# Two-layer model: convolution, stick-breaking and gated linear attention, feed-forward, expert layers

A Trainium2 kernel in raw Bass, and a series of changes to it. Each change is traced through the code, then its result is given.

The kernel runs two layers of a mixer with three branches (a 31-tap convolution, stick-breaking attention and gated linear attention), a gated feed-forward after layer 0 and routed experts after layer 1. Weight units stream by DMA through a ring of six `raw` slots and all but the `ada` units are split into a high and a low part, and the TensorEngine multiplies these parts into PSUM banks that the Scalar and Vector engines read. Each engine runs its own instruction stream, and most of the mixer's side work hangs on `hook(layer, i)`, which places it between weight units. Activations live at fixed offsets of one SBUF arena whose areas are reused. Ordering across engines comes only from hand-placed semaphores such as `bank_read`, `conv_done` and `pool_taps`.

## The inputs

The reference program's inputs, by name, type and shape:

~~~text
x: float32 [1, 256, 1024]
c: float32 [1, 1024]
ada_w: float32 [2, 1024, 6144]
ada_b: float32 [2, 6144]
mix_pre_g: float32 [2, 1024]
mix_post_g: float32 [2, 1024]
ffn_pre_g: float32 [2, 1024]
ffn_post_g: float32 [2, 1024]
w_in: float32 [2, 1024, 7696]
gla_a2: float32 [2, 16, 512]
gla_a_b: float32 [2, 512]
conv_dw: float32 [2, 31, 512]
conv_dw_b: float32 [2, 512]
conv_ln_g: float32 [2, 512]
conv_ln_b: float32 [2, 512]
gla_norm_g: float32 [2, 512]
w_conv_out: float32 [2, 512, 1024]
w_sb_out: float32 [2, 512, 1024]
w_gla_out: float32 [2, 512, 1024]
w_o: float32 [2, 1024, 1024]
ffn_w_gate: float32 [1, 1024, 2816]
ffn_w_up: float32 [1, 1024, 2816]
ffn_w_down: float32 [1, 2816, 1024]
router_w: float32 [1, 1024, 8]
moe_w_gate: float32 [1, 8, 1024, 3584]
moe_w_up: float32 [1, 8, 1024, 3584]
moe_w_down: float32 [1, 8, 3584, 1024]
~~~

## The kernel

This version passes the check below. Parts that the changes do not touch are left out, as marked.

~~~python
from contextlib import ExitStack
import concourse.bass as bass
import numpy as np
from concourse import mybir
F32 = mybir.dt.float32
F32R = mybir.dt.float32r
I32 = mybir.dt.int32
U32 = mybir.dt.uint32
ALU = mybir.AluOpType
ACT = mybir.ActivationFunctionType
P = 128
D = 1024
T = 256
DEPTH = 2
KC = D // P
CONV = 512
TAPS = 31
SB_HEADS, SB_DH = 8, 64
GLA_HEADS, GLA_D = 4, 128
CH = 64
RANK = 16
D_FF = 2816
N_EXP = 8
D_FFE = 3584
EPS = 1e-6
WORDS = 2048
RAW = 6
SPLIT = 2
LAG = 2
WBANKS = 3
FT = D_FFE // 512
EU = 6 * FT
Z_UNITS = 18
G_UNITS = 12
PAIRS = D_FF // 256
O_SB = 2 * CONV
O_GLA = O_SB + 3 * 512
O_LR = O_GLA + 4 * 512
O_GATES = O_LR + RANK
# ... lines 40 to 47 left out
def plan():
    units = [("ada", 0, 0, k) for k in range(KC)]
    for layer in range(DEPTH):
        later = [("ada", 0, g, k) for g in (1, 2) for k in range(KC)] if layer == 0 else []
        for u in range(Z_UNITS + G_UNITS):
            units.append(("z", layer, u, 0))
            if later and (u < 9 or u % 2):
                units.append(later.pop(0))
        units += [("out", layer, b, h) for b in (1, 0, 2) for h in range(2)]
        units += [("wo", layer, q, 0) for q in range(4)]
        if layer == 0:
            later = [("ada", 1, g, k) for g in range(3) for k in range(KC)]
            for t in range(PAIRS + 1):
                if t < PAIRS:
                    units += [("gate", 0, t, 0)] + later[:1] + [("up", 0, t, 0)] + later[1:2]
                    later = later[2:]
                if t:
                    units += [("down", 0, t - 1, 0)] + later[:1]
                    later = later[1:]
    return units
PLAN = plan()
N_UNITS = len(PLAN)
W_UNITS = [u for u in PLAN if u[0] != "ada"]
N_W = len(W_UNITS)
POS = {u: n for n, u in enumerate(PLAN)}
WPOS = {u: n for n, u in enumerate(W_UNITS)}
def ahead(i, n):
    if i < 3:
        return [i]
    return [j for j in ((i, i + 1) if i == 3 else (i + 1,)) if j < n]
def slots():
    slot, freed, last = {}, {}, [-1] * 4
    for w, u in enumerate(W_UNITS):
        if u[0] == "z" and u[2] < 28:
            own = (0, 1, 2)
            if u[2] == 0:
                last[2] = w - 1
        elif u[0] in ("z", "out"):
            own = (0, 1)
        else:
            own = (0, 1, 3)
            if u[:1] + u[2:3] == ("wo", 0):
                last[3] = w - 1
        slot[u] = min(own, key=lambda i: last[i])
        freed[u] = last[slot[u]] + 1
        last[slot[u]] = w
    return slot, freed
SLOT, FREED = slots()
MOE_SLOTS = [SLOT[u] for u in W_UNITS[-3:]]
assert len(set(MOE_SLOTS)) == 3
VECS = {}
_at = 0
for _name, _n in (("mix_pre_g", 8), ("mix_post_g", 8), ("ffn_pre_g", 8), ("ffn_post_g", 8),
                  ("ada_b", 48), ("gla_a_b", 4), ("conv_dw_b", 4), ("conv_ln_g", 4),
                  ("conv_ln_b", 4), ("gla_norm_g", 4), ("conv_dw", 4 * TAPS)):
    VECS[_name] = (_at, _n)
    _at += _n
V_LAYER = _at
N_VEC = DEPTH * V_LAYER + KC
A_X = 0
A_H = A_X + 2048
A_GATES = A_H + 2048
A_Y = A_GATES + 6144
YW = TAPS - 1 + T
A_SQ = A_Y + 4 * YW
A_SK = A_SQ + 1024
A_SV = A_SK + 1024
A_GQ = A_SV + 1024
A_GK = A_GQ + 1024
A_GV = A_GK + 1024
A_GG = A_GV + 1024
A_ST = A_GG + 1024
A_CONST = A_ST + 2048
C_ID, C_ONES, C_LNEG, C_NEG = (A_CONST + P * i for i in range(4))
C_RS = A_CONST + 4 * P
C_RT = C_RS + T
C_MOD = C_RT + T
C_VEC = C_MOD + DEPTH * 80
C_COND = C_VEC + N_VEC
C_DEC = C_COND + KC
C_EPS = C_DEC + 16
A_END = C_EPS + 8
def program(nc, x_t, vecs, glr_w, a2, router, stream, experts, out_t):
    with ExitStack() as ctx:
        def sb(name, shape, dt=F32):
            return ctx.enter_context(nc.sbuf_tensor(name, shape, dt))
        def sem(name):
            return ctx.enter_context(nc.semaphore(name))
# ... lines 136 to 143 left out
        bank = [ctx.enter_context(nc.psum_tensor(f"bank{i}", [P, 512], F32)) for i in range(8)]
        WB = bank[0:3]
        Z = bank[3:5]
        O = bank[5:7]
        M = bank[7]
# ... lines 149 to 156 left out
        def split_area(at, *dims):
            n = int(np.prod(dims))
            if len(dims) == 1:
                return acts[:, at:at + n]
            return acts[:, at:at + n].rearrange("p (a b) -> p a b", a=dims[0])
        def f32(ap):
            return ap.bitcast(F32)
# ... lines 164 to 173 left out
        glr = area(A_GATES + 4096 + 640, T)
        ypad = area(A_Y, 4, YW)
        sq, sk, sv = area(A_SQ, 4, T), area(A_SK, 4, T), area(A_SV, 2, 512)
        gq, gk, gv, gg = area(A_GQ, 4, T), area(A_GK, 4, T), area(A_GV, 2, 512), area(A_GG, 4, T)
        conv_acc, conv_tmp = area(A_H, 4, T), area(A_H + 1024, 4, T)
        sig = area(A_ST, 2, T)
        stick_e = [area(A_ST + 512 * i, 2, T) for i in range(2)]
# ... lines 181 to 191 left out
        def mod(layer, i):
            at = C_MOD + 80 * layer + 8 * i
            return ar[:, at:at + 8]
        SH_M, SC_M, G_M, SH_F, SC_F, G_F, A_M, P_M, A_F, P_F = range(10)
        def vec(layer, name):
            at, n = VECS[name]
            at += C_VEC + V_LAYER * layer
            return ar[:, at:at + n]
# ... lines 200 to 206 left out
        def bcast(row, n):
            return row.unsqueeze(1).to_broadcast([P, n, T])
# ... lines 209 to 231 left out
        def flat(buffer):
            return buffer.rearrange("p a b -> p (a b)")[:, 0:384]
        SCATTER = (bank[2], bank[3], bank[7], bank[4])
        FB = Z + O
        ADA_TURN = (3, 6, 9)
# ... lines 237 to 252 left out
                                                  sem("stick_sp_ready"), sem("stick_sp_masked"))
        arg_ready, att_ready, att_masked, o_ready = (sem("stick_arg_ready"), sem("stick_att_ready"),
                                                     sem("stick_att_masked"), sem("stick_o_ready"))
        o_split = sem("stick_o_split")
        la_ready, la_read, soft_ready = sem("log_a_ready"), sem("log_a_read"), sem("softplus_ready")
        cum_ready, exp_ready, dec_ready = sem("cumulated"), sem("exponentials_ready"), sem("decayed_ready")
        ke_ready, sc_ready, ke_copied, sc_copied = (sem("k_end_turned"), sem("gla_scores_ready"),
                                                    sem("k_end_copied"), sem("gla_scores_copied"))
        sc_masked, ds_ready, st_ready = sem("gla_scores_masked"), sem("d_state_ready"), sem("states_ready")
        go_ready, go_copied, gs_ready = sem("gla_o_ready"), sem("gla_o_copied"), sem("gla_sums_ready")
        gr_ready = sem("gla_roots_ready")
        conv_done, mean_ready, mean_copied, centred = (sem("conv_done"), sem("conv_mean_ready"),
                                                       sem("conv_mean_copied"), sem("conv_centred"))
        cv_squared, var_ready, cv_root, cv_scaled = (sem("conv_squared"), sem("conv_var_ready"),
                                                   sem("conv_root_ready"), sem("conv_scaled"))
        cv_silu, gg_silu, gates_ready = sem("conv_silu_ready"), sem("gg_silu_ready"), sem("gates_ready")
        a_split, c_split, s_split = sem("conv_split"), sem("gla_split"), sem("merged_split")
        merged_pair, merged_hi = sem("merged_pair"), sem("merged_high")
        y_copied, x_updated = sem("y_copied"), sem("x_updated")
        ff_split, down_copied = sem("ffn_split"), sem("ffn_down_copied")
        stored = sem("output_stored")
        conv_taps, pool_taps, scans = sem("conv_taps"), sem("pool_conv_taps"), sem("scans")
        pool_products = sem("pool_conv_products")
        htok_turned, htok_copied = sem("h_turned"), sem("h_tok_copied")
        logits_done, gap_ready, exp_done = sem("logits_done"), sem("logit_gap_ready"), sem("router_exp_done")
        routed, counted, list_ready = sem("routed"), sem("tokens_counted"), sem("overflow_list_ready")
        moe_consts = sem("moe_constants_written")
        sel_ready, sel_turned = sem("selection_ready"), sem("selection_turned")
        gathered, xe_hi_done, xe_split = sem("gathered"), sem("expert_input_high"), sem("expert_input_split")
        silu_done, act_done, turned = sem("silu_done"), sem("act_done"), sem("act_turned")
        ae_hi_done, ae_split = sem("act_high"), sem("act_split")
        ye_copied, scattered, moe_added = sem("expert_y_copied"), sem("scattered"), sem("moe_added")
        sel_zeroed, sel_w_ready = sem("selection_zeroed"), sem("weighted_selection_ready")
        block = ctx.enter_context(nc.Block())
        def mixer_units(layer):
            return [u for u in W_UNITS if u[1] == layer and u[0] in ("z", "out", "wo")]
        def mixer_place(u):
            return mixer_units(u[1]).index(u)
        BANKS = {}
# ... lines 292 to 303 left out
        FFN_UNITS = [u for u in W_UNITS if u[0] in ("gate", "up", "down")]
        def two(ap):
            return ap.rearrange("p (a b) -> p a b", a=2)
        def wait_read(eng, u):
            for b, before in BANKS[u]:
                eng.wait_ge(bank_read[b], before + 1)
        def moe_unit(step, k, rounds=0):
            n, w = N_UNITS + k, N_W + k
            landed = step * (16 * EU // RAW) + rounds * 16 + 16 * (n // RAW + 1)
            return n % RAW, landed, MOE_SLOTS[k % 3], step * EU + rounds * RAW + w
# ... lines 314 to 323 left out
        def _(sp):
            def load(n, value, src):
                sp.wait_ge(released, value)
                sp.dma_start(raw[:, n % RAW, :], src).then_inc(loaded[n % RAW], 16)
            sp.dma_start(ar[:, C_VEC:C_VEC + N_VEC], vecs).then_inc(vec_loaded, 16)
            for n in range(RAW):
# ... lines 330 to 339 left out
            def expert_step(step, expert):
                with sp.Fori(0, EU // RAW) as q:
                    for s in range(RAW):
                        load(N_UNITS + s, step * EU + q * RAW + (N_UNITS + s - RAW + 1),
                             experts[bass.ds(expert * EU + q * RAW + s, 1), :, :].rearrange(
                                 "a p n -> p (a n)"))
            with sp.Fori(0, N_EXP) as g:
                expert_step(g, g)
            over_steps(sp, expert_step)
            sp.wait_ge(x_updated, 2 * DEPTH * KC)
            sp.dma_start(out_t, x).then_inc(stored, 16)
            sp.wait_ge(stored, 16)
        @block.gpsimd
        def _(pool):
            pool.memset(neg, -1.0).then_inc(consts, 1)
            pool.memset(ones, 1.0).then_inc(consts, 1)
            pool.memset(ar[:, C_EPS:C_EPS + 8], EPS).then_inc(consts, 1)
            pool.wait_ge(consts, 3)
            pool.affine_select(l_neg, neg, [[-1, P]], ALU.is_ge, 0.0, 0, 1).then_inc(consts, 1)
            pool.affine_select(ident, ones, [[-1, P]], ALU.is_equal, 0.0, 0, 1).then_inc(consts, 1)
            products = [0]
            def taps(layer, k0, k1):
                for k in range(k0, k1):
                    w = vec(layer, "conv_dw")[:, TAPS * 3 + k:TAPS * 3 + k + 1]
                    src, acc, product = ypad[:, 3, k:k + T], conv_acc[:, 3, :], conv_tmp[:, k % 2, :]
                    if k == 0:
                        pool.tensor_scalar(acc, src, w, vec(layer, "conv_dw_b")[:, 3:4],
                                           ALU.mult, ALU.add).then_inc(pool_taps, 1)
                        continue
                    if k > 1:
                        pool.wait_ge(pool_taps, TAPS * layer + k - 1)
                    pool.tensor_scalar(product, src, w, None, ALU.mult).then_inc(pool_products, 1)
                    products[0] += 1
                    pool.wait_ge(pool_products, products[0])
                    pool.wait_ge(pool_taps, TAPS * layer + k)
                    pool.tensor_tensor(acc, acc, product, ALU.add).then_inc(pool_taps, 1)
            for layer in range(DEPTH):
                if layer:
                    pool.wait_ge(ada_reduced, 6)
                    pool.wait_ge(ff_split, PAIRS)
                pool.dma_start(wglr, glr_w[layer]).then_inc(lr_loaded, 16)
                pool.dma_start(a2_sb[0:RANK, :], a2[layer]).then_inc(lr_loaded, 16)
                pool.memset(ypad[:, :, 0:TAPS - 1], 0.0).then_inc(pad_zeroed, 1)
                wait_read(pool, ("z", layer, 3, 0))
                taps(layer, 0, 20)
                for i in range(SB_HEADS + 1):
                    if i < SB_HEADS:
                        s = stick_s[i % 2][:, :, 0:P]
                        pool.wait_ge(sp_ready, layer * SB_HEADS + i + 1)
                        pool.affine_select(s, s, [[0, 2], [1, P]], ALU.is_gt, 0.0, 0, -1).then_inc(sp_masked, 1)
                    if i:
                        e = stick_e[(i - 1) % 2][:, :, 0:P]
                        pool.wait_ge(att_ready, layer * SB_HEADS + i)
                        pool.affine_select(e, e, [[0, 2], [1, P]], ALU.is_gt, 0.0, 0, -1).then_inc(att_masked, 1)
                taps(layer, 20, TAPS)
                pool.wait_ge(sc_copied, 2 * (layer + 1))
                both = area(A_GQ, 8, P)
# ... lines 397 to 405 left out
        def _(act):
            steps, norms = [0], [0]
            def link(ins):
                steps[0] += 1
                ins.then_inc(act_step, 1)
                act.wait_ge(act_step, steps[0])
            def write_hi(u):
                slot = POS[u] % RAW
                act.wait_ge(loaded[slot], 16 * (POS[u] // RAW + 1))
                if FREED[u]:
                    act.wait_ge(consumed, FREED[u])
                act.activation(w_hi[SLOT[u]], raw[:, slot, :], ACT.Copy).then_inc(hi_written, 1)
            def root(to, sums, n, done):
                act.activation(to, sums, ACT.Sqrt, bias=eps, scale=1.0 / n).then_inc(done, 1)
            def norm(sums=M):
                norms[0] += 1
                act.wait_ge(norm_sum, norms[0])
                root(rt, sums[:, 0:T], D, norm_root)
            def norm_x(updates):
                for q in range(4):
                    if updates:
                        act.wait_ge(x_updated, KC * (updates - 1) + 2 * q + 2)
                    act.activation(squares[:, 2 * q:2 * q + 2, :], x[:, 2 * q:2 * q + 2, :],
                                   ACT.Square).then_inc(norm_squares, 1)
                norm()
            def shift(layer, b, count, split_too=True):
                for c in range(KC):
                    act.wait_ge(h_scaled, KC * (count - 1) + c + 1)
                    bias = mod(layer, b)[:, c:c + 1]
                    if split_too:
                        act.activation(h_hi[:, c, :], hf[:, c, :], ACT.Identity, bias=bias)
                    act.activation(hf[:, c, :], hf[:, c, :], ACT.Identity, bias=bias).then_inc(h_ready, 1)
            def merged_high(layer, half):
                for q in (2 * half, 2 * half + 1):
                    act.wait_ge(merged_pair, 4 * layer + q + 1)
                    act.activation(h_hi[:, 2 * q:2 * q + 2, :], merged[:, 2 * q:2 * q + 2, :],
                                   ACT.Copy).then_inc(merged_hi, 1)
            def copy_unit(u, to, func=ACT.Copy, scale=1.0):
                act.wait_ge(consumed, WPOS[u] + 1)
                b = BANKS[u][0][0]
                act.activation(to, two(bank[b]), func, scale=scale).then_inc(bank_read[b], 1)
            neg_b = area(C_DEC, 16)[:, 0:4]
            def evacuate(layer, i, u):
# ... lines 449 to 456 left out
                elif u[0] == "z" and 10 <= i < Z_UNITS:
                    part, h = divmod(i - 10, 2)
                    to = gv[:, :, 256 * h:256 * h + 256] if part == 2 else \
                        (gq, gk, None, gg)[part][:, 2 * h:2 * h + 2, :]
                    copy_unit(u, to, scale=GLA_D ** -0.5 if part == 0 else 1.0)
                elif u[0] == "z" and i >= Z_UNITS:
# ... lines 463 to 487 left out
            def stick_att(layer, hh):
                act.wait_ge(arg_ready, layer * SB_HEADS + hh + 1)
                act.activation(flat(stick_e[hh % 2]), Z[hh % 2][:, 0:384], ACT.Exp).then_inc(att_ready, 1)
            def log_a(layer, half):
# ... lines 492 to 494 left out
                for k in range(2):
                    h = 2 * half + k
                    act.activation(cum[:, h, :], M[:, T * k:T * k + T], ACT.Abs,
                                   bias=vec(layer, "gla_a_b")[:, h:h + 1]).then_inc(la_read, 1)
                    act.activation(gap[:, h, :], M[:, T * k:T * k + T], ACT.Relu,
                                   bias=neg_b[:, h:h + 1], scale=-1.0).then_inc(la_read, 1)
            def hook(layer, i):
                if i == 1:
# ... lines 503 to 511 left out
                    shift(layer, SH_M, 2 * layer + 1)
                    act.activation(neg_b, vec(layer, "gla_a_b"), ACT.Copy, scale=-1.0).then_inc(lr_copied, 1)
                if i == 2:
                    act.wait_ge(lr_ready, layer + 1)
# ... lines 516 to 552 left out
                if i == 28:
                    act.wait_ge(centred, layer + 1)
                    act.activation(conv_tmp, conv_acc, ACT.Square).then_inc(cv_squared, 1)
                if i == 29:
                    act.wait_ge(var_ready, layer + 1)
                    root(rt, Z[1][:, 0:T], CONV, cv_root)
                if i == 30:
                    act.wait_ge(cv_scaled, layer + 1)
                    for c in range(4):
                        act.activation(conv_tmp[:, c, :], conv_acc[:, c, :], ACT.Silu,
                                       bias=vec(layer, "conv_ln_b")[:, c:c + 1],
                                       scale=vec(layer, "conv_ln_g")[:, c:c + 1]).then_inc(cv_silu, 1)
                    act.activation(gg, gg, ACT.Silu).then_inc(gg_silu, 1)
                if i == 31:
# ... lines 567 to 574 left out
            def mixer_norms(layer):
                norm()
                norm_x(2 * layer + 1)
                shift(layer, SH_F, 2 * layer + 2, split_too=(layer == 0))
# ... lines 579 to 614 left out
            def moe_hi(step, k, rounds=0):
                slot, landed, s, w = moe_unit(step, k, rounds)
                act.wait_ge(loaded[slot], landed)
                act.wait_ge(consumed, w - SPLIT)
                act.activation(w_hi[s], raw[:, slot, :], ACT.Copy).then_inc(hi_written, 1)
            def silu_tile(step, k, odd, rounds=0):
                act.wait_ge(consumed, moe_unit(step, k, rounds)[3] + 1)
                act.activation(silu_e[odd], bank[2 * odd][:, :], ACT.Silu).then_inc(silu_done, 1)
# ... lines 623 to 638 left out
            def expert_result(step):
                act.wait_ge(sel_turned, step + 1)
                act.activation(sel_t, bank[7][:, 0:T], ACT.Copy).then_inc(ye_copied, 1)
                for half in range(2):
                    act.activation(y_e[:, 512 * half:512 * half + 512], bank[5 + half][:, :],
                                   ACT.Copy).then_inc(ye_copied, 1)
# ... lines 645 to 654 left out
        def _(dve):
            steps, norms = [0], [0]
            def link(ins):
                steps[0] += 1
                ins.then_inc(dve_step, 1)
                dve.wait_ge(dve_step, steps[0])
            def write_lo(u):
                w = WPOS[u]
                dve.wait_ge(hi_written, w + 1)
                dve.tensor_tensor(w_lo[SLOT[u]], raw[:, POS[u] % RAW, :], f32(w_hi[SLOT[u]]),
                                  ALU.subtract).then_inc(lo_written, 1)
                dve.wait_ge(lo_written, w + 1)
                dve.sem_inc(released, 1)
            def add_ada(u):
                _, layer, g, k = u
                n = POS[u]
                dve.wait_ge(loaded[n % RAW], 16 * (n // RAW + 1))
                acc = ada_acc[layer, g]
                w = raw[:, n % RAW, :]
                if k == 0:
                    if (layer, g) == (0, 1):
                        dve.wait_ge(ada_reduced, 1)
                    ins = dve.tensor_scalar(acc, w, cond[:, 0:1], None, ALU.mult)
                else:
                    ins = dve.scalar_tensor_tensor(acc, w, cond[:, k:k + 1], acc, ALU.mult, ALU.add)
                ins.then_inc(released, 1)
                dve.wait_ge(released, n + 1)
                if k == KC - 1:
                    dve.sem_inc(ada_summed, 1)
            def finish_mods(layer, g):
                dve.wait_ge(ada_reduced, 3 * layer + g + 1)
                at = C_MOD + 80 * layer + 16 * g
                link(dve.tensor_tensor(ar[:, at:at + 16], M[:, 16 * g:16 * g + 16],
                                       vec(layer, "ada_b")[:, 16 * g:16 * g + 16], ALU.add))
                if g == 0:
                    ins = dve.scalar_tensor_tensor(mod(layer, A_M), mod(layer, SC_M), 1.0,
                                                   vec(layer, "mix_pre_g"), ALU.add, ALU.mult)
                elif g == 1:
                    ins = dve.tensor_tensor(mod(layer, P_M), mod(layer, G_M), vec(layer, "mix_post_g"), ALU.mult)
                else:
                    link(dve.tensor_tensor(mod(layer, P_F), mod(layer, G_F), vec(layer, "ffn_post_g"), ALU.mult))
                    ins = dve.scalar_tensor_tensor(mod(layer, A_F), mod(layer, SC_F), 1.0,
                                                   vec(layer, "ffn_pre_g"), ALU.add, ALU.mult)
                ins.then_inc(mods_ready, 1)
                dve.wait_ge(mods_ready, 3 * layer + g + 1)
            def split(hi, lo, src, done, value):
                link(dve.tensor_copy(hi, src))
                dve.tensor_tensor(lo, src, f32(hi), ALU.subtract).then_inc(done, 1)
                dve.wait_ge(done, value)
            def reciprocal_rms():
                norms[0] += 1
                dve.wait_ge(norm_root, norms[0])
                link(dve.reciprocal(rs, rt))
            def norm_in(layer, a, count, split_too=True):
                if count > 1:
                    reciprocal_rms()
                for c in range(KC + 2):
# ... lines 712 to 714 left out
                    if c >= 2 and split_too:
                        dve.wait_ge(h_ready, KC * (count - 1) + c - 1)
                        dve.tensor_tensor(h_lo[:, c - 2, :], hf[:, c - 2, :], f32(h_hi[:, c - 2, :]),
                                          ALU.subtract).then_inc(h_split, 1)
            def norm_out(src, layer, p, count):
                reciprocal_rms()
                for c in range(KC + 1):
                    if c < KC:
                        steps[0] += 1
                        dve.scalar_tensor_tensor(src[:, c, :], src[:, c, :], mod(layer, p)[:, c:c + 1], rs,
                                                 ALU.mult, ALU.mult).then_inc(dve_step, 1)
                    if c:
                        dve.wait_ge(dve_step, steps[0] - (c < KC))
                        dve.tensor_tensor(x[:, c - 1, :], x[:, c - 1, :], src[:, c - 1, :],
                                          ALU.add).then_inc(x_updated, 1)
                dve.wait_ge(x_updated, KC * count)
            def glu(layer, h):
                u = ("z", layer, 2 * h + 1, 0)
                wait_read(dve, ("z", layer, 2 * h, 0))
                dve.wait_ge(consumed, WPOS[u] + 1)
                dve.wait_ge(pad_zeroed, layer + 1)
                b, before = BANKS[u][0]
                dve.tensor_tensor(ypad[:, 2 * h:2 * h + 2, TAPS - 1:YW], two(bank[b]), sig,
                                  ALU.mult).then_inc(bank_read[b], 1)
                dve.wait_ge(bank_read[b], before + 1)
            taps_done = {}
            def taps(layer, i):
                for n in range(2):
                    for c in range(3):
                        first = (4, 4, 6)[c]
                        k = TAPS * (i - first) // (26 - first) + n
                        if i < first or k >= TAPS * (i - first + 1) // (26 - first):
                            continue
                        w = vec(layer, "conv_dw")[:, TAPS * c + k:TAPS * c + k + 1]
                        src, acc = ypad[:, c, k:k + T], conv_acc[:, c, :]
                        if k == 0:
                            ins = dve.tensor_scalar(acc, src, w, vec(layer, "conv_dw_b")[:, c:c + 1],
                                                    ALU.mult, ALU.add)
                        else:
                            dve.wait_ge(conv_taps, taps_done[c])
                            ins = dve.scalar_tensor_tensor(acc, src, w, acc, ALU.mult, ALU.add)
                        ins.then_inc(conv_taps, 1)
                        tap_count[0] += 1
                        taps_done[c] = tap_count[0]
            tap_count = [0]
            def stick_sp(layer, hh):
                n = layer * SB_HEADS + hh
                dve.wait_ge(ln_ready, n + 1)
                if hh >= 2:
                    dve.wait_ge(arg_ready, n - 1)
                dve.scalar_tensor_tensor(flat(stick_s[hh % 2]), Z[hh % 2][:, 0:384], 0.0,
                                         flat(stick_e[hh % 2]), ALU.max, ALU.add).then_inc(sp_ready, 1)
            def stick_out(layer, c):
                dve.wait_ge(o_ready, layer * SB_HEADS + 2 * c + 2)
                split(br_hi[1][:, c, :], br_lo[1][:, c, :], O[c % 2][:, 0:T], o_split, 4 * layer + c + 1)
            def gla_cum(layer):
                dve.wait_ge(soft_ready, layer + 1)
                link(dve.tensor_tensor(cum, cum, gap, ALU.add))
                for h in range(GLA_HEADS):
                    for c in range(4):
                        s = cum[:, h, CH * c:CH * c + CH]
                        ins = dve.tensor_tensor_scan(gap[:, h, CH * c:CH * c + CH], ones[:, 0:CH], s, 0.0,
                                                     ALU.mult, ALU.add)
                        ins.then_inc(scans, 1)
                dve.wait_ge(scans, 16 * (layer + 1))
# ... lines 780 to 783 left out
            def gla_decay(layer):
                dve.wait_ge(exp_ready, 3 * (layer + 1))
                link(dve.tensor_copy(area(C_DEC, 16), area(A_SV, 16, CH)[:, :, CH - 1]))
                link(dve.tensor_tensor(e_in, gq, e_in, ALU.mult))
                link(dve.tensor_tensor(gap, gk, gap, ALU.mult))
                dve.tensor_tensor(e_out, gk, e_out, ALU.mult).then_inc(dec_ready, 1)
            def gla_states(layer):
                for j in range(3):
                    src = (M, Z[0], Z[1])[j]
                    dve.wait_ge(ds_ready, 3 * layer + j + 1)
                    if j == 0:
                        ins = dve.tensor_copy(states[0], src[:, :])
                        link(ins)
                    else:
                        for h in range(GLA_HEADS):
                            c = P * h
                            ins = dve.scalar_tensor_tensor(states[j][:, c:c + P], states[j - 1][:, c:c + P],
                                                           decay[:, h, j:j + 1], src[:, c:c + P],
                                                           ALU.mult, ALU.add)
                            link(ins)
                dve.sem_inc(st_ready, 1)
            def gla_scale(layer):
                dve.wait_ge(gr_ready, 2 * (layer + 1))
                link(dve.reciprocal(gla_rs, gla_sq))
                for h in range(GLA_HEADS):
                    link(dve.scalar_tensor_tensor(gla_o[:, h, :], gla_o[:, h, :],
                                                  vec(layer, "gla_norm_g")[:, h:h + 1], gla_rs[:, h, :],
                                                  ALU.mult, ALU.mult))
            def merge(layer, i, u):
# ... lines 813 to 828 left out
                for j in range(2):
# ... lines 830 to 832 left out
                    m = merged[:, 2 * q:2 * q + 2, :]
                    ins = dve.tensor_tensor(m, m, gates[:, 8 * b + 2 * q:8 * b + 2 * q + 2, :], ALU.add)
                    if b == 2:
                        ins.then_inc(merged_pair, 1)
                    else:
                        link(ins)
            def hook(layer, i):
                if i == 1:
                    if layer == 0:
                        finish_mods(0, 0)
                    norm_in(layer, A_M, 2 * layer + 1)
                if layer == 0 and i == 12:
                    finish_mods(0, 1)
                if layer == 0 and i == 24:
                    finish_mods(0, 2)
                if 0 <= i - 11 < SB_HEADS:
                    stick_sp(layer, i - 11)
                if i >= 14 and (i - 14) % 2 == 0 and (i - 14) // 2 < 4:
                    stick_out(layer, (i - 14) // 2)
                if i == 3:
                    glu(layer, 0)
                if i == 5:
                    glu(layer, 1)
                if 4 <= i < 26:
                    taps(layer, i)
                if i == 26:
                    dve.wait_ge(conv_taps, tap_count[0])
                    dve.sem_inc(conv_done, 1)
                if i == 21:
                    gla_cum(layer)
                if i == 22:
                    gla_decay(layer)
                if i == 25:
                    gla_states(layer)
                if i == 27:
                    gla_scale(layer)
                    dve.wait_ge(mean_copied, layer + 1)
                    dve.tensor_tensor(conv_acc, conv_acc, bcast(rt, 4), ALU.subtract).then_inc(centred, 1)
                if i == 29:
                    dve.wait_ge(centred, layer + 1)
                    dve.wait_ge(cv_root, layer + 1)
                    link(dve.reciprocal(rs, rt))
                    dve.tensor_tensor(conv_acc, conv_acc, bcast(rs, 4), ALU.mult).then_inc(cv_scaled, 1)
                if i == 30:
                    dve.wait_ge(consumed, WPOS["z", layer, 27, 0] + 1)
                    dve.wait_ge(cv_silu, 4 * (layer + 1))
                    split(br_hi[0], br_lo[0], conv_tmp, a_split, layer + 1)
                if i == 32:
                    dve.wait_ge(gg_silu, layer + 1)
# ... lines 882 to 888 left out
            def mixer_out(layer):
                for j in range(4):
                    wait_read(dve, ("wo", layer, j, 0))
                norm_out(y, layer, P_M, 2 * layer + 1)
# ... lines 893 to 949 left out
            dve.wait_ge(exp_done, 1)
            link(dve.tensor_scalar(prob[:, :, 0], prob[:, :, 1], 1.0, None, ALU.add))
            link(dve.reciprocal(prob[:, :, 0], prob[:, :, 0]))
            link(dve.tensor_tensor(prob[:, :, 1], prob[:, :, 1], prob[:, :, 0], ALU.mult))
            for t in range(2):
                link(dve.tensor_scalar(pick[:, t, :], iota8, index_f[:, t, 0:1], None, ALU.is_equal))
                link(dve.tensor_scalar(pick2[:, t, :], iota8, index_f[:, t, 1:2], None, ALU.is_equal))
                link(dve.tensor_scalar(comb[:, t, :], pick[:, t, :], prob[:, t, 0:1], None, ALU.mult))
# ... lines 958 to 991 left out
            def multiply(step, k, odd, t, rounds=0):
                dve.wait_ge(silu_done, step * FT + t + 1)
                dve.wait_ge(consumed, moe_unit(step, k, rounds)[3] + 1)
                dve.tensor_tensor(act_e[odd], bank[2 * odd + 1][:, :], silu_e[odd],
                                  ALU.mult).then_inc(act_done, 1)
            def split_tile(step, odd, t):
                dve.wait_ge(turned, step * FT + t + 1)
                dve.tensor_copy(ae_hi[odd], bank[4][:, :]).then_inc(ae_hi_done, 1)
                dve.wait_ge(ae_hi_done, step * FT + t + 1)
                dve.tensor_tensor(ae_lo[odd], bank[4][:, :], f32(ae_hi[odd]), ALU.subtract).then_inc(ae_split, 1)
            def select(step, to, w, ready):
                column = dve.value_load(ints[0:1, bass.ds(step + 8, 1)], min_val=0, max_val=15)
                for t in range(2):
                    col = bass.ds(column + 16 * t, 1)
                    dve.tensor_scalar(to[:, P * t:P * t + P], iota, places_f[:, col], w[:, col],
                                      ALU.is_equal, ALU.mult).then_inc(ready, 1)
            def split_input(step, half):
                dve.wait_ge(gathered, step * 2 + half + 1)
                src = (bank[7], bank[4])[half]
                c = 512 * half
                dve.tensor_copy(xe_hi[:, c:c + 512], src[:, :]).then_inc(xe_hi_done, 1)
                dve.wait_ge(xe_hi_done, step * 2 + half + 1)
                dve.tensor_tensor(xe_lo[:, c:c + 512], src[:, :], f32(xe_hi[:, c:c + 512]),
                                  ALU.subtract).then_inc(xe_split, 1)
            def add_result(step):
                for p in range(4):
                    dve.wait_ge(scattered, step * 4 + p + 1)
                    to = moe_y[:, 512 * p:512 * p + 512]
                    dve.tensor_tensor(to, to, SCATTER[p][:, :], ALU.add).then_inc(moe_added, 1)
            def expert_step(step, expert):
                for k in range(4):
# ... lines 1023 to 1048 left out
        def _(pe):
            norms = [0]
            pe.wait_ge(consts, 5)
            def parts(w, slot):
                return ((w_hi[slot], True), (w_hi[slot], False), (w_lo[slot], True))
            def reduce_mods(layer, g):
# ... lines 1055 to 1059 left out
                mm.then_inc(ada_reduced, 1)
            def norm_sums(first=0, last=4, squares=squares, sums=M):
                for q in range(first, last):
                    pe.wait_ge(norm_squares, 4 * norms[0] + q + 1)
# ... lines 1064 to 1069 left out
            def begin(u):
                pe.wait_ge(lo_written, WPOS[u] + 1)
                for b, before in BANKS[u]:
                    if before:
                        pe.wait_ge(bank_read[b], before)
                return SLOT[u]
            def project(u, hi, lo, ready=None, before=0, chunks=1):
                s = begin(u)
                out = two(bank[BANKS[u][0][0]])
# ... lines 1079 to 1108 left out
            def project_down(u):
# ... lines 1110 to 1112 left out
                for f in range(2):
                    for c in range(KC):
                        out = two(FB[c // 2])
                        for n, (w, high) in enumerate(parts(u, s)):
                            first = t == 0 and f == 0 and n == 0 and c % 2 == 0
                            last = t == PAIRS - 1 and f == 1 and n == 2
                            mm = pe.matmul(out[:, c % 2, :], w[:, 1024 * f + P * c:1024 * f + P * c + P],
                                           (ff_hi if high else ff_lo)[t % 2][:, f, :],
                                           start=first, stop=last, skip_group_check=True)
                mm.then_inc(consumed, 1)
            def stick_z(layer, hh):
# ... lines 1124 to 1193 left out
                    out = two(O[h // 2])[:, h % 2, :]
                    for t in range(2):
                        pe.matmul(out[:, P * t:P * t + P], gv[:, t, P * h:P * h + P],
                                  s_t[:, 512 * t + P * h:512 * t + P * h + P], start=(t == 0), stop=False,
                                  skip_group_check=True)
                    for j in range(1, 4):
                        mm = pe.matmul(out[:, CH * j:CH * j + CH], states[j - 1][:, P * h:P * h + P],
                                       e_in[:, h, CH * j:CH * j + CH], start=False, stop=(j == 3),
                                       skip_group_check=True)
                    if h % 2:
                        mm.then_inc(go_ready, 1)
            def gla_sums(layer):
                pe.wait_ge(go_copied, 4 * (layer + 1))
                for t in range(2):
                    pe.matmul((M, Z[0])[t][:, :], ones, area(A_ST + 512 * t, 512), start=True,
                              stop=True).then_inc(gs_ready, 1)
            def conv_sums(layer, src, ready, value, done):
                pe.wait_ge(ready, value)
                pe.wait_ge(pool_taps, TAPS * (layer + 1))
                for c in range(4):
                    mm = pe.matmul(Z[1][:, 0:T], ones, src[:, c, :], start=(c == 0), stop=(c == 3))
                mm.then_inc(done, 1)
            def hook(layer, i):
                if i == 0:
                    low_rank(layer)
                if layer == 0 and i == 10:
                    pe.wait_ge(lr_copied, 2)
                    reduce_mods(0, 1)
                if layer == 0 and i == 22:
                    pe.wait_ge(la_read, 8)
                    reduce_mods(0, 2)
                if 0 <= i - 12 < SB_HEADS:
                    stick_o(layer, i - 12)
                if 0 <= i - 11 < SB_HEADS:
                    stick_sum(layer, i - 11)
                if 0 <= i - 10 < SB_HEADS:
                    if i == 10:
# ... lines 1231 to 1244 left out
                if i == 26:
                    gla_sums(layer)
                    conv_sums(layer, conv_acc, conv_done, layer + 1, mean_ready)
                if i == 28:
                    conv_sums(layer, conv_tmp, cv_squared, layer + 1, var_ready)
            norm_sums()
            pe.wait_ge(norm_root, 1)
# ... lines 1252 to 1314 left out
            def moe_begin(step, k, rounds=0):
                _, _, s, w = moe_unit(step, k, rounds)
                pe.wait_ge(lo_written, w + 1)
                return s
            def gate_up(step, k, b, half, rounds=0):
# ... lines 1320 to 1327 left out
                mm.then_inc(consumed, 1)
            def down(step, k, odd, half, t, first=False, last=False, rounds=0):
                if half == 0:
                    pe.wait_ge(ae_split, step * FT + t + 1)
# ... lines 1332 to 1342 left out
            def turn(step, odd, t):
                pe.wait_ge(act_done, step * FT + t + 1)
                for c in range(4):
                    mm = pe.transpose(bank[4][:, P * c:P * c + P], act_e[odd][:, P * c:P * c + P], ident)
                mm.then_inc(turned, 1)
# ... lines 1348 to 1357 left out
            def turn_selection():
                for t in range(2):
                    mm = pe.transpose(bank[7][:, P * t:P * t + P], sel_w[:, P * t:P * t + P], ident)
                mm.then_inc(sel_turned, 1)
# ... lines 1362 to 1370 left out
            def expert_step(step, expert):
# ... lines 1372 to 1391 left out
                turn_selection()
            def tile(step, r, rounds, t, first):
                k, odd = 4 + 6 * r, 1 - r
                for j in range(2):
# ... lines 1396 to 1411 left out
    def channels(v):
        return v.reshape(-1, P).T
# ... lines 1414 to 1422 left out
    def rows(w, chunks):
        return w.reshape(chunks, P, -1).transpose(1, 0, 2).reshape(P, WORDS)
# ... lines 1425 to 1445 left out
        def pair(w, t):
            c = w[:, 512 * t:512 * t + 512]
            return [rows(c[512 * h:512 * h + 512], 4) for h in range(2)]
        def downs(t):
            w = f["moe_w_down"][0, e]
            return [rows(w[512 * t + 256 * h:512 * t + 256 * h + 256], 2) for h in range(2)]
# ... lines 1452 to 1458 left out
    def turned(v):
        return v.T.reshape(KC, P, T).transpose(1, 0, 2)
# ... lines 1461 to 1469 left out
def kernel(**inputs):
# ... lines 1471 to 1474 left out
    for name, a in lay_out(inputs).items():
        a = np.ascontiguousarray(a)
        arrays[f"in_{name}"] = a
        args[name] = nc.dram_tensor(f"in_{name}", a.shape, mybir.dt.from_np(a.dtype), kind="ExternalInput").ap()
    args["out_t"] = nc.dram_tensor("out_t", (P, KC, T), F32, kind="ExternalOutput").ap()
# ... lines 1480 to 1483 left out
~~~

## The check

Each version is built for the chip and then run in the instruction-level simulator with its race detector on. The run must end, and the outputs must be finite and agree with the reference within bounds. A version can fail by a data race (a PSUM bank conflict among them), a semaphore race, a deadlock, NaN or inf, wrong values, a read of memory that it has not written, or a refusal by the build. The simulator fills memory that was never written with NaN and refuses most reads of bytes that still belong to an earlier tile.

## Change 1, to the kernel above

~~~diff
--- before.py
+++ after.py
@@ -738,13 +738,9 @@
                                   ALU.mult).then_inc(bank_read[b], 1)
                 dve.wait_ge(bank_read[b], before + 1)
             taps_done = {}
-            def taps(layer, i):
-                for n in range(2):
+            def taps(layer, k0, k1):
+                for k in range(k0, k1):
                     for c in range(3):
-                        first = (4, 4, 6)[c]
-                        k = TAPS * (i - first) // (26 - first) + n
-                        if i < first or k >= TAPS * (i - first + 1) // (26 - first):
-                            continue
                         w = vec(layer, "conv_dw")[:, TAPS * c + k:TAPS * c + k + 1]
                         src, acc = ypad[:, c, k:k + T], conv_acc[:, c, :]
                         if k == 0:
@@ -854,7 +850,7 @@
                 if i == 5:
                     glu(layer, 1)
                 if 4 <= i < 26:
-                    taps(layer, i)
+                    taps(layer, TAPS * (i - 4) // 22, TAPS * (i - 3) // 22)
                 if i == 26:
                     dve.wait_ge(conv_taps, tap_count[0])
                     dve.sem_inc(conv_done, 1)
~~~

The change makes the Vector engine's `taps` take a range of taps and apply each to channels 0, 1 and 2 on one schedule starting at hook 4. Two things are to be checked: whether `glu(layer, 1)` has written `ypad[:, 2, :]` before any tap reads it, and whether the ranges passed at hooks 4 to 25 cover all `TAPS` taps exactly once.

`glu(layer, 1)` stands under `if i == 5:` and is the line that fills `ypad[:, 2:4, TAPS - 1:YW]`, which is channels 2 and 3, columns 30 to 285. GPSIMD's memset of `ypad[:, :, 0:TAPS - 1]` covers columns 0 to 29 only. At hook 4 the new call passes 31 * 0 // 22 = 0 and 31 * 1 // 22 = 1, so tap 0 is issued for c = 0, 1 and 2. For c = 2 its source `ypad[:, c, k:k + T]` is columns 0 to 255 of channel 2.

The `k == 0` branch carries no wait, and the writer comes later in the same DVE stream, at hook 5. In layer 0, columns 30 to 255 of channel 2, 226 columns, therefore have no value when `dve.tensor_scalar` reads them into `conv_acc[:, 2, :]`.

The ranges themselves are whole: each hook's end, `TAPS * (i - 3) // 22`, is the next hook's start, and hook 25 ends at 31. Every tap is issued once per channel; the fault is channel 2's early start.

Verdict: it reads memory that it has not written, or goes out of bounds.

Result: the version read memory that it had not written, or went out of bounds.

~~~text
RuntimeError: Attempt to read data for sbuf tensor arena (id: 9) accessed memory that's partially uninitialized
~~~

## Change 2, to the kernel above

This one passes the check and is taken as given; later changes start from it.

~~~diff
--- before.py
+++ after.py
@@ -360,19 +360,24 @@
             products = [0]
             def taps(layer, k0, k1):
                 for k in range(k0, k1):
-                    w = vec(layer, "conv_dw")[:, TAPS * 3 + k:TAPS * 3 + k + 1]
-                    src, acc, product = ypad[:, 3, k:k + T], conv_acc[:, 3, :], conv_tmp[:, k % 2, :]
+                    for c in (2, 3):
+                        w = vec(layer, "conv_dw")[:, TAPS * c + k:TAPS * c + k + 1]
+                        src, acc = ypad[:, c, k:k + T], conv_acc[:, c, :]
+                        if k == 0:
+                            pool.tensor_scalar(acc, src, w, vec(layer, "conv_dw_b")[:, c:c + 1],
+                                               ALU.mult, ALU.add).then_inc(pool_taps, 1)
+                        else:
+                            pool.tensor_scalar(conv_tmp[:, c - 2 * (k % 2), :], src, w, None,
+                                               ALU.mult).then_inc(pool_products, 1)
+                            products[0] += 1
                     if k == 0:
-                        pool.tensor_scalar(acc, src, w, vec(layer, "conv_dw_b")[:, 3:4],
-                                           ALU.mult, ALU.add).then_inc(pool_taps, 1)
                         continue
-                    if k > 1:
-                        pool.wait_ge(pool_taps, TAPS * layer + k - 1)
-                    pool.tensor_scalar(product, src, w, None, ALU.mult).then_inc(pool_products, 1)
-                    products[0] += 1
-                    pool.wait_ge(pool_products, products[0])
-                    pool.wait_ge(pool_taps, TAPS * layer + k)
-                    pool.tensor_tensor(acc, acc, product, ALU.add).then_inc(pool_taps, 1)
+                    for c in (2, 3):
+                        acc = conv_acc[:, c, :]
+                        pool.wait_ge(pool_products, products[0] + c - 3)
+                        pool.wait_ge(pool_taps, 2 * TAPS * layer + 2 * k + c - 3)
+                        pool.tensor_tensor(acc, acc, conv_tmp[:, c - 2 * (k % 2), :],
+                                           ALU.add).then_inc(pool_taps, 1)
             for layer in range(DEPTH):
                 if layer:
                     pool.wait_ge(ada_reduced, 6)
@@ -738,13 +743,9 @@
                                   ALU.mult).then_inc(bank_read[b], 1)
                 dve.wait_ge(bank_read[b], before + 1)
             taps_done = {}
-            def taps(layer, i):
-                for n in range(2):
-                    for c in range(3):
-                        first = (4, 4, 6)[c]
-                        k = TAPS * (i - first) // (26 - first) + n
-                        if i < first or k >= TAPS * (i - first + 1) // (26 - first):
-                            continue
+            def taps(layer, k0, k1):
+                for k in range(k0, k1):
+                    for c in (0, 1):
                         w = vec(layer, "conv_dw")[:, TAPS * c + k:TAPS * c + k + 1]
                         src, acc = ypad[:, c, k:k + T], conv_acc[:, c, :]
                         if k == 0:
@@ -854,7 +855,7 @@
                 if i == 5:
                     glu(layer, 1)
                 if 4 <= i < 26:
-                    taps(layer, i)
+                    taps(layer, TAPS * (i - 4) // 22, TAPS * (i - 3) // 22)
                 if i == 26:
                     dve.wait_ge(conv_taps, tap_count[0])
                     dve.sem_inc(conv_done, 1)
~~~

## Change 3, on top of change 2

~~~diff
--- before.py
+++ after.py
@@ -743,9 +743,13 @@
                                   ALU.mult).then_inc(bank_read[b], 1)
                 dve.wait_ge(bank_read[b], before + 1)
             taps_done = {}
-            def taps(layer, k0, k1):
-                for k in range(k0, k1):
-                    for c in (0, 1):
+            def taps(layer, i):
+                for n in range(2):
+                    for c in range(3):
+                        first = (4, 4, 6)[c]
+                        k = TAPS * (i - first) // (26 - first) + n
+                        if i < first or k >= TAPS * (i - first + 1) // (26 - first):
+                            continue
                         w = vec(layer, "conv_dw")[:, TAPS * c + k:TAPS * c + k + 1]
                         src, acc = ypad[:, c, k:k + T], conv_acc[:, c, :]
                         if k == 0:
@@ -855,7 +859,7 @@
                 if i == 5:
                     glu(layer, 1)
                 if 4 <= i < 26:
-                    taps(layer, TAPS * (i - 4) // 22, TAPS * (i - 3) // 22)
+                    taps(layer, i)
                 if i == 26:
                     dve.wait_ge(conv_taps, tap_count[0])
                     dve.sem_inc(conv_done, 1)
@@ -1210,7 +1214,7 @@
                               stop=True).then_inc(gs_ready, 1)
             def conv_sums(layer, src, ready, value, done):
                 pe.wait_ge(ready, value)
-                pe.wait_ge(pool_taps, TAPS * (layer + 1))
+                pe.wait_ge(pool_taps, 2 * TAPS * (layer + 1))
                 for c in range(4):
                     mm = pe.matmul(Z[1][:, 0:T], ones, src[:, c, :], start=(c == 0), stop=(c == 3))
                 mm.then_inc(done, 1)
~~~

The change restores the Vector engine's staggered `taps` over channels 0 to 2, keeps GPSIMD on channels 2 and 3, and doubles the `pool_taps` count awaited in `conv_sums`. Two things are to be checked: whether each slice of `conv_acc` is accumulated by one engine only, and whether `2 * TAPS * (layer + 1)` equals the increments GPSIMD makes to `pool_taps` by that layer's end.

GPSIMD's loop `for c in (2, 3):` writes `conv_acc[:, c, :]`, first with the `k == 0` `tensor_scalar` and then with one addition per tap. The restored DVE `taps` loops over `range(3)`. With `first` = 6 for c = 2, hook 6 gives k = 31 * 0 // 20 + 0 = 0, and `dve.tensor_scalar(acc, src, w, ...)` writes `conv_acc[:, 2, :]` too.

GPSIMD starts once `wait_read(pool, ("z", layer, 3, 0))` passes, which the DVE's `glu(layer, 1)` releases at hook 5. From there to tap 19 GPSIMD waits only on `pool_products` and `pool_taps`. The DVE's tap 0 has no wait, and its later taps wait only on `conv_taps`. No line orders the DVE's write after GPSIMD's additions on channel 2, so two engines write the same 256 columns unsynchronised, and either can wipe out the other's partial sum.

The count in `conv_sums` is right: GPSIMD makes 2 increments at each of 31 taps, 62 per layer, so the total by a layer's end is `2 * TAPS * (layer + 1)`. That wait holds the TensorEngine only and leaves the two writers racing.

Verdict: it fails with a data race.

Result: the version failed with a data race.

~~~text
RaceCondition: Single-core race (core 0)
WRITE(arena) without proper synchronization with prior op WRITE(arena) which is Pool instruction #22, but this WRITE is only synchronized with Pool instructions through #13.
Prior Instruction I-358 :  PL TensorTensor wait:S[pool_conv_taps]>=3 out=[dt.float32@arena_set+2560:[[22272, 128], [1, 256]]] in=[dt.float32@arena_set+2560:[[22272, 128], [1, 256]], dt.float32@arena_set+3584:[[22272, 128], [1, 256]]] op=AluOpType.add  update:S[pool_conv_taps]++1
[cut]
~~~

## Change 4, on top of change 2

~~~diff
--- before.py
+++ after.py
@@ -1210,7 +1210,7 @@
                               stop=True).then_inc(gs_ready, 1)
             def conv_sums(layer, src, ready, value, done):
                 pe.wait_ge(ready, value)
-                pe.wait_ge(pool_taps, TAPS * (layer + 1))
+                pe.wait_ge(pool_taps, 2 * TAPS * (layer + 1))
                 for c in range(4):
                     mm = pe.matmul(Z[1][:, 0:T], ones, src[:, c, :], start=(c == 0), stop=(c == 3))
                 mm.then_inc(done, 1)
~~~

The change doubles the `pool_taps` count that `conv_sums` awaits, with GPSIMD computing channels 2 and 3 and the Vector engine channels 0 and 1. Two things are to be checked: whether `2 * TAPS * (layer + 1)` is reached only after every GPSIMD write to `conv_acc` for that layer, and whether GPSIMD's waits order each reuse of a `conv_tmp` slice after its previous read.

Per layer GPSIMD increments `pool_taps` twice at k = 0 and twice at each of taps 1 to 30, 62 in all, each on a write to `conv_acc`. The new threshold is 62, then 124, so it is met only when every one of those writes has completed. All 62 are issued before `pool.wait_ge(sc_copied, 2 * (layer + 1))`. The loop ahead of `taps(layer, 20, TAPS)` waits for heads that the TensorEngine handles at hooks 10 to 19, before `conv_sums` at hook 26, and the kernel above, which passes, already waits there for GPSIMD's last addition, so no circle forms.

Slice `c - 2 * (k % 2)` is 2 and 3 for even taps, 0 and 1 for odd ones, so tap k reuses the slices of tap k - 2. Within a layer, tap k - 2's additions are increments 2k - 3 and 2k - 2. Tap k - 1's additions wait for exactly those counts before tap k's products are issued. The Trainium skill's GPSIMD Engine Reference has each core finish one instruction before the next, so increments arrive in issue order. Across the layers, layer 0's tap 30 waits for 59 and 60, which covers tap 29's slices before layer 1's tap 1 reuses them, and layer 1's tap 1 waits for 63 and 64, which covers increments 61 and 62 before tap 2 reuses tap 30's slices.

Verdict: it passes the check.

Result: the version passed the check.
